# A change to a kernel

A Trainium2 kernel in raw Bass. Each change is traced through the code before it is run; then its result is given, and at the end why.

## The inputs

From the reference program:

~~~python
D_MODEL = 1024
BATCH = 1
SEQ = 512
DEPTH = 2
MEM_LEN = 256
N_BRANCH = 4
CHUNK = 64
EPS = 1e-6
MLSTM_HEADS = 4
MLSTM_HD = D_MODEL // (N_BRANCH * MLSTM_HEADS)
MLSTM_W = MLSTM_HEADS * MLSTM_HD
CONV_WIDTH = 4
GLA_HEADS = 4
GLA_DK = D_MODEL // (2 * N_BRANCH * GLA_HEADS)
GLA_DV = D_MODEL // (N_BRANCH * GLA_HEADS)
GLA_QK_W = GLA_HEADS * GLA_DK
GLA_V_W = GLA_HEADS * GLA_DV
GLA_RANK = 16
GLA_TAU = 16.0
S5_GROUP = 16
S5_GROUPS = D_MODEL // (N_BRANCH * S5_GROUP)
S5_W = S5_GROUPS * S5_GROUP
S5_STATE = 64
S5_DT_MIN = 0.001
S5_DT_MAX = 0.1
HGRN_HEADS = 4
HGRN_DK = D_MODEL // (N_BRANCH * HGRN_HEADS)
HGRN_W = HGRN_HEADS * HGRN_DK
XATTN_HEADS = 4
XATTN_HD = D_MODEL // XATTN_HEADS
MLP_HIDDEN = 4 * D_MODEL
MIX_SPLIT_WIDTHS = (
    MLSTM_W, MLSTM_W, MLSTM_W, MLSTM_HEADS, MLSTM_HEADS, MLSTM_W,
    GLA_QK_W, GLA_QK_W, GLA_V_W, GLA_RANK, GLA_V_W,
    S5_W,
    HGRN_W, HGRN_W, HGRN_W, HGRN_W,
    N_BRANCH * D_MODEL,
)
~~~

The reference program's inputs, by name, type and shape:

~~~text
x: float32 [1, 512, 1024]
mem: float32 [1, 256, 1024]
norm_mix: float32 [2, 1024]
w_in: float32 [2, 1024, 7192]
mlstm_conv_w: float32 [2, 4, 512]
mlstm_conv_b: float32 [2, 512]
mlstm_i_bias: float32 [2, 4]
mlstm_f_bias: float32 [2, 4]
mlstm_norm: float32 [2, 256]
gla_w_a2: float32 [2, 16, 128]
gla_b_a: float32 [2, 128]
gla_norm: float32 [2, 256]
s5_lam_re: float32 [2, 16, 64]
s5_lam_im: float32 [2, 16, 64]
s5_b_re: float32 [2, 16, 64, 16]
s5_b_im: float32 [2, 16, 64, 16]
s5_c_re: float32 [2, 16, 16, 64]
s5_c_im: float32 [2, 16, 16, 64]
s5_d: float32 [2, 16, 16]
s5_log_step: float32 [2, 16]
s5_w_glu: float32 [2, 256, 512]
s5_b_glu: float32 [2, 512]
hgrn_lb_logits: float32 [2, 256]
hgrn_norm: float32 [2, 256]
w_branch: float32 [2, 4, 256, 1024]
w_out: float32 [2, 1024, 1024]
norm_xattn: float32 [2, 1024]
norm_mem: float32 [2, 1024]
xattn_w_q: float32 [2, 1024, 1024]
xattn_w_kv: float32 [2, 1024, 2048]
xattn_w_o: float32 [2, 1024, 1024]
norm_mlp: float32 [2, 1024]
mlp_w1: float32 [2, 1024, 4096]
mlp_w2: float32 [2, 4096, 1024]
norm_final: float32 [1024]
~~~

## The kernel

This version passes the check below. Parts that the changes do not touch are left out, as marked.

~~~python
from contextlib import ExitStack
import numpy as np
import concourse.bass as bass
from concourse import mybir
F32 = mybir.dt.float32
F32R = mybir.dt.float32r
I32 = mybir.dt.int32
ALU = mybir.AluOpType
ACT = mybir.ActivationFunctionType
P = 128
D = 1024
KC = D // P
# ... lines 13 to 58 left out
    def put(name, a):
        at, n = CCOL[name]
        c[:a.shape[0], at:at + n] = a
    r = np.arange(P)
    put("ident", np.eye(P, dtype=np.float32))
    put("head_mean", (r[:, None] // HD == r[None, :] // HD).astype(np.float32) / HD)
    put("mean", np.full((P, P), 1.0 / D, np.float32))
    put("ones", np.ones((P, 64), np.float32))
    t = np.arange(CH)
    put("neg", np.where(r[:, None] % CH <= t[None, :], 0.0, NEG).astype(np.float32))
    put("reset", np.broadcast_to((np.arange(SEQ) % CH != 0).astype(np.float32), (P, SEQ)))
    pair = np.zeros((4, 2, P), np.float32)
    head = np.zeros((4, 4, 64), np.float32)
    for h in range(4):
        pair[h, h // 2, 64 * (h % 2):64 * (h % 2) + 64] = 1.0
        head[h, h, :] = 1.0
    put("pair_sel", np.concatenate([pair.reshape(4, 256), np.zeros((28, 256)), pair.reshape(4, 256)]))
    put("head_sel", head.reshape(4, 256))
    put("parity", np.stack([(r // 16) % 2 == 0, (r // 16) % 2 == 1], 1).astype(np.float32))
    m = np.zeros((P, len(LEVELS), CH), np.int32)
    s = r[:, None] % CH
    tt = t[None, :]
    for n, w in enumerate(LEVELS):
        if w == 0:
            m[:, n] = s == tt
        else:
            m[:, n] = (s // (2 * w) == tt // (2 * w)) & (s % (2 * w) < w) & (tt % (2 * w) >= w)
    return c, m.reshape(P, -1)
def block_order():
    order = [(n, "full") for n in ("r_i", "g_v", "r_f", "r_q", "g_qk", "narrow", "g_r", "r_g", "gate3_0", "m_q", "m_k", "m_v", "m_o",
# ... lines 89 to 95 stand in the diff
        order += [(f"q{c}", "full"), (f"kv{4 + c}", "full")]
    order = [(n, "branch" if n.startswith("branch") else kind) for n, kind in order]
    order += [(f"o{c}", "full") for c in range(4)]
    ups, downs = [[(f"up{q}_{c}", "full") for c in range(4)] for q in range(4)], [
        [(f"down{q}_{c}", "full") for c in range(4)] for q in range(4)]
    order += ups[0] + ups[1] + downs[0] + ups[2] + downs[1] + ups[3] + downs[2] + downs[3]
    return order
BLOCKS = block_order()
BLOCK = {name: n for n, (name, _) in enumerate(BLOCKS)}
UNIT, UNITS = {}, []
for _name, _kind in BLOCKS:
    UNIT[_name] = len(UNITS)
    UNITS += [(_name, n) for n in range(4 if _kind == "full" else 1)]
NUNIT = len(UNITS)
RING = 9
UW = 2 * BW
LEAD = 5
NARROW = 80
U4_AFTER = [("branch0_1", 0), ("gate0_2", 0), ("gate0_2", 1), ("gate0_2", 2)]
def units_of(name):
    return 1 if name.startswith("branch") else 4
def is_last(u):
    name, part = UNITS[u]
    return part == units_of(name) - 1
ALL_UNITS = DEPTH * NUNIT
NBLOCK = len(BLOCKS)
INNER = [sum(not is_last(v % NUNIT) for v in range(u + 1)) for u in range(ALL_UNITS)]
COME = [16 * sum(3 if UNITS[v % NUNIT][0] == "narrow" else 1 for v in range(_u % RING, _u + 1, RING)) for _u in range(ALL_UNITS)]
PER_LAYER = dict(
    params_in=80, s5_u4_in=256, s5_wglu_in=16, attn_mem_base_in=16, ms_done=3, hg_scores=7, ga_done=1, hg_kt_done=2,
# ... lines 126 to 135 left out
    th_used=38, hg_diff=13, s5_prm=1, hg_picked=14, hg_x=6, hg_kdecay_ready=1, hg_state_ready=2, y_act=8, y_ready=8,
# ... lines 137 to 142 left out
def build(nc, ins, out):
# ... lines 144 to 149 left out
    with ctx:
# ... lines 151 to 173 left out
        R = lambda a, n=1: YR[:, 8 + a:8 + a + n, :]
# ... lines 175 to 188 left out
        def of_layer(s, count):
            return s, count + now[0] * PER_LAYER[s.name]
# ... lines 191 to 219 left out
        th_ready, th_used = sem("th_ready"), sem("th_used")
# ... lines 221 to 252 left out
            def slot(self, h):
                return (h % 2) * 2 + h // 2 if self.J == 2 else h
        hg = Mixer("hg", 2, HD, 4, 2, 6, 0, 8, 10, 14, 18, 20, 22, 10, 12, 1.0, 0.5, "hgrn_norm")
        gl = Mixer("gl", 1, GDK, 26, 27, 28, 32, 30, 10, 12, 14, 20, 22, 12, 10, 1.0 / 16.0, GDK ** -0.5, "gla_norm")
        CIN = YR[:, 8:8 + 5, :].rearrange("p a b -> p (a b)")[:, 0:4 * 515].rearrange("p (j t) -> p j t", j=4)
        MV = Rf(5, 2).rearrange("p (t c) -> p t c", t=TT)
        MO = [R(8)[:, 0, :], R(7)[:, 0, :]]
        MQK = [R(a)[:, 0, :] for a in (9, 0, 1, 2)]
        MTHG = [R(16 + j)[:, 0, :] for j in range(4)]
        MBD = Rf(14, 4).rearrange("p (h t s) -> p h t s", h=4, t=TT)
        MATT = Rf(18, 2).rearrange("p (b c) -> p b c", b=2)
        MKT = Rf(20, 2).rearrange("p (t j b v) -> p t j b v", t=TT, j=2, b=2)
        MS = [Rf(a, 2)[:, 0:7 * 128].rearrange("p (c v) -> p c v", c=7) for a in (22, 28)]
        MQT, MEM_E = R(10, 2), R(12, 2)
        MDA, MOO, MSQ = R(20, 2), R(18, 2), R(22, 2)
        MC = (HD ** -0.5) / 4.0
        MAW = Rf(32, 1)[:, 0:256].rearrange("p (t c) -> p t c", t=TT)
        MDEC = SM[:, 0:16].rearrange("p (j c) -> p j c", j=2)
        m_names = ("cin_ready", "cv_ready", "mth_ready", "a1", "v1", "aw_done", "rows_out",
                   "ib_done", "ib_ready", "mex_done", "mex_v", "mex_ready", "mqk_done", "matt_ready", "mbd_ready",
                   "mkt_done", "mkt_ready", "mkv_done", "ms_ready", "mo_done", "mh_ready", "stack_ready")
        ms = {n: sem("mlstm_" + n) for n in m_names}
        XP = Rf(0, 4).rearrange("p (r t u c) -> p r u t c", r=2, u=S5_T, t=8)
        CL = Rf(0, 4).rearrange("p (r j t c) -> p r j t c", r=2, j=S5_T, t=8)
        BT = Rf(8, 4).rearrange("p (t r s) -> p t r s", t=8, r=2)
        U4 = YR[:, 5:7, :].rearrange("p a b -> p (a b)").rearrange("p (t n) -> p t n", t=8)
        KTm = Rf(16, 2).rearrange("p (a u c) -> p a u c", a=2, u=S5_T)
        SW = [Rf(20 + 2 * n, 2).rearrange("p (t n) -> p t n", t=8) for n in range(2)]
        TB = [sb(f"s5_phases{n}", [P, 1024])[:, :].rearrange("p (t n) -> p t n", t=8) for n in range(2)]
        SZ = [Rf(4, 2), Rf(6, 2)]
        ST = [Rf(12, 2), Rf(14, 2), Rf(18, 2)]
# ... lines 284 to 290 stand in the diff
        PW = sb("s5_pw", [P, 2, S5_T + 1, 8])
        PS = sb("s5_small", [P, 24, 8])
        S5T = [sb("s5_tmp", [P, 32]), PS[:, 19:23, :].rearrange("p a b -> p (a b)")]
        s_names = ("prm", "sin_in", "sin_ready", "xp_zero", "xp_ready", "cp_ready", "ct_done", "ct_ready", "bt_done", "bt_ready", "kk_done", "kk_ready",
                   "cl_ready", "u_ready", "w_done", "u4_in", "x_ready", "y_done", "wglu_in", "ys_ready", "sq", "poly", "tanh",
                   "ge_ready", "glu_done", "val_ready")
        ss = {n: sem("s5_" + n) for n in s_names}
        MHhi = YS_R[:, 8:16, :]
        MHlo = YS_R[:, 16:24, :]
        MBASE = Rf(28, 4).rearrange("p (k m) -> p k m", k=KC)
        MMhi = YS_R[:, 28:32, :].rearrange("p a b -> p (a b)").rearrange("p (k m) -> p k m", k=KC)
        MMlo = YS_R[:, 32:36, :].rearrange("p a b -> p (a b)").rearrange("p (k m) -> p k m", k=KC)
        MMX = Rf(16, 4).rearrange("p (k m) -> p k m", k=KC)
        KTt = Rf(28, 4).rearrange("p (k m) -> p k m", k=KC)
        VM = YR[:, 0:4, :].rearrange("p a b -> p (a b)").rearrange("p (m c) -> p m c", m=2)
        PB = [Rf(0, 2).rearrange("p (t m) -> p t m", t=TT), Rf(2, 2).rearrange("p (t m) -> p t m", t=TT)]
        PTB = [R(4, 2), R(6, 2)]
        OThi, OTlo = YS_R[:, 16:24, :], YS_R[:, 24:32, :]
        RC, RN = SM[:, 24:28], SM[:, 28:32]
        AST = PS[:, 0:8, :].rearrange("p a b -> p (a b)").rearrange("p (n t) -> p n t", n=4)
        a_names = ("base_free", "mem_base_in", "mmx", "mm_hi", "mm_ready", "kt_ready", "vm_ready", "q_ready", "sc_done", "mx_ready", "p_exp", "p_ready",
                   "pt_done", "pt_ready", "o_done", "ohi_ready", "osplit_ready")
        at = {n: sem("attn_" + n) for n in a_names}
        def score_pair(h):
            return G[psum_set("o0")[0]] if h % 2 else M[0:2]
        def out_pair(h):
            return M[0:2] if h == 2 else G[psum_set("o1")[0]]
        APT = M[2:4]
        up_a, up_v, uphi, uplo = sem("up_relu"), sem("up_squared"), sem("up_hi"), sem("up_ready")
        FB = [G[(DEPTH * NBLOCK - 2) % 2], G[(DEPTH * NBLOCK - 1) % 2], M[0:2], M[2:4]]
        UPX = [TH[:, b, :] for b in range(2)]
# ... lines 322 to 326 left out
        block = ctx.enter_context(nc.Block())
        def chained(eng, chain):
            count = {}
            def do(ins, s=None):
                s = chain if s is None else s
                count[s.name] = count.get(s.name, 0) + 1
# ... lines 333 to 346 left out
        def _(sp):
# ... lines 348 to 390 left out
            for L in range(DEPTH):
                now[0] = L
                for unit, (name, part) in enumerate(UNITS):
                    u = L * NUNIT + unit
                    row = part * 2 * P
# ... lines 396 to 406 left out
                    elif name.startswith("gate"):
# ... lines 408 to 434 left out
                                     mem[0].rearrange("(t p) d -> p t d", p=P)).then_inc(p_rows, 16)
                        sp.dma_start(LM[:, :, :], level_masks.rearrange("p (l c) -> p l c", c=CH)).then_inc(p_rows, 16)
                        sp.wait_ge(p_pe, 1)
                        for _ in param_rows(0, p_rows):
                            pass
                        rows1 = param_rows(1, p_x[1])
                        sp.wait_ge(p_pe, 7)
                    if 9 <= u < 18:
                        for _ in range(3):
                            next(rows1, None)
                    if u == UNIT["gate3_0"]:
                        sp.wait_ge(p_act, 7)
                        sp.dma_start(mem_scratch, YR[:, 0:4, :].rearrange("p a b -> p (a b)")).then_inc(p_out, 16)
                    if unit == 10:
                        if L:
                            sp.wait_ge(ss["kk_done"], L * PER_LAYER["s5_kk_done"])
                        sp.dma_start(WA2[:, :], gla_w_a2[L]).then_inc(params_in, 16)
                        for r, (b, c) in enumerate(((s5_b_re, s5_c_re), (s5_b_im, s5_c_im))):
                            sp.dma_start(BRI[:, r, :, :], b[L].rearrange("(t a) q h -> (a q) t h", a=2)).then_inc(params_in, 16)
                            sp.dma_start(CRI[:, r, :, :], c[L].rearrange("(f g) h q -> (g h) f q", f=2)).then_inc(params_in, 16)
                    if (name, part) in U4_AFTER:
                        i4 = U4_AFTER.index((name, part))
                        if i4 == 0:
                            sp.wait_ge(*of_layer(ss["u_ready"], 2))
                            last_set, last_used = psum_set("branch1_3")
                            sp.wait_ge(gemm_done[last_set], 2 * last_used + 2)
                        for uu in range(S5_T):
                            j = S5_T - 1 - uu
                            src = UU[32 * i4:32 * i4 + 32, :, :].rearrange("p f (j n) -> p f j n", j=S5_T)[:, :, j, :]
                            sp.dma_start(U4[32 * uu:32 * uu + 32, i4::4, :], src).then_inc(ss["u4_in"], 16)
# ... lines 465 to 471 stand in the diff
            for t in range(TT):
                sp.wait_ge(f_act, 2 + t + 1)
                sp.wait_ge(f_vec, t + 1)
                sp.dma_start(out[0, t * P:(t + 1) * P, :], flat(R(2 * t, 2))).then_inc(p_out, 16)
            sp.wait_ge(p_out, 16 + 16 * TT)
        @block.gpsimd
        def _(pool):
            for u in range(ALL_UNITS):
                raw, hi, lo = unit_at(u)
                pool.wait_ge(split_hi, u + 1)
                half = raw.shape[-1] // 2
                pool.tensor_tensor(lo[:, 0:half], raw[:, 0:half], hi[:, 0:half].bitcast(F32), ALU.subtract)
                pool.tensor_tensor(lo[:, half:], raw[:, half:], hi[:, half:].bitcast(F32), ALU.subtract).then_inc(split_ready, 1)
        @block.tensor
        def _(pe):
            def mm(o, w, a, start=True, stop=True):
                return pe.matmul(o, w, a, start=start, stop=stop, skip_group_check=True)
            def parts(name, hi, lo, kind="fm", n=SEQ, ready=None, ready_at=0):
                s, used = psum_set(name)
                if used:
                    pe.wait_ge(gemm_free[s], 2 * used)
                u0, units, kcs = first_unit(name), units_of(name), 2
                for un in range(units):
                    u = u0 + un
                    wide = NARROW if kind == "narrow" else BW
                    w_at = lambda W, k, c, m: W[:, u % RING, k * wide + c:k * wide + c + m]
                    nt = {"fm": 2, "tm": n // P, "narrow": 1}[kind]
                    first = True
                    for reg in range(nt):
                        for k in range(kcs):
# ... lines 502 to 535 left out
            def some(block, n):
                for _ in range(n):
                    next(block)
            def rest(block):
                for _ in block:
                    pass
            def gemm(*args, **kind):
                rest(parts(*args, **kind))
# ... lines 544 to 591 left out
            def outputs(m):
                pe.wait_ge(*of_layer(m.s_ready, 2))
                for j in range(2):
                    for t in range(TT):
                        for a in range(2):
                            part = slice(64 * a, 64 * a + 64)
                            for h in (2 * j, 2 * j + 1):
                                rows = slice(64 * (h % 2), 64 * (h % 2) + 64)
                                at_ = m.slot(h) * 256 + t * CH
                                i = mm(M[2 * a + j][rows, t * CH:(t + 1) * CH], m.V[part, t, HD * h:HD * h + HD], m.att[part, at_:at_ + CH], start=t == 0, stop=False)
# ... lines 602 to 617 left out
            def gate_gemm(n, c):
                gemm(f"gate{n}_{c}", *H)
            def gate_parts(n, c):
                return parts(f"gate{n}_{c}", *H)
            def branch_gemm(n, c):
                if c == 0:
                    pe.wait_ge(*of_layer(y_ready, 2 * BRANCH_NO[n] + 2))
                y = YB[BRANCH_AT[n]]
                gemm(f"branch{n}_{c}", lambda k: y[0][:, k, :], lambda k: y[1][:, k, :])
# ... lines 627 to 655 left out
            for L in range(DEPTH):
                now[0] = L
                block = parts("r_i", *U, kind="tm", ready=u_ready)
                some(block, 2 if L else 1)
                if L == 0:
# ... lines 661 to 665 left out
                    rest(block)
# ... lines 667 to 669 left out
                rest(block)
# ... lines 671 to 685 left out
                some(block, 1)
# ... lines 687 to 689 left out
                rest(block)
# ... lines 691 to 693 left out
                some(block, 2)
                scores(hg, 2)
                rest(block)
                scores(hg, 3)
                block = gate_parts(3, 0)
                some(block, 2)
                scores(hg, 4)
                rest(block)
                scores(hg, 5)
                block = parts("m_q", *H)
                some(block, 2)
                scores(hg, 6)
                some(block, 1)
                decayed_keys(hg)
                rest(block)
                state_in(hg)
                block = parts("m_k", *H)
                some(block, 2)
                outputs(hg)
                some(block, 1)
                head_norm(0, hg.SQ)
                rest(block)
                scores(gl, 0)
                block = parts("m_v", *H, kind="tm")
                some(block, 3)
                scores(gl, 1)
                rest(block)
                block = parts("m_o", *H)
                some(block, 2)
                scores(gl, 2)
                rest(block)
                branch_gemm(3, 0)
                scores(gl, 3)
                block = gate_parts(3, 1)
                some(block, 3)
                scores(gl, 4)
                rest(block)
                branch_gemm(3, 1)
                block = gate_parts(3, 2)
                some(block, 1)
                scores(gl, 5)
                rest(block)
                scores(gl, 6)
                branch_gemm(3, 2)
                block = gate_parts(3, 3)
                decayed_keys(gl)
                some(block, 1)
                state_in(gl)
                rest(block)
                branch_gemm(3, 3)
                outputs(gl)
                block = parts("s_u", *H)
                some(block, 1)
                head_norm(1, gl.SQ)
                rest(block)
                gate_gemm(1, 0)
# ... lines 750 to 759 left out
                branch_gemm(1, 0)
                gate_gemm(1, 1)
# ... lines 762 to 776 left out
                branch_gemm(1, 1)
# ... lines 778 to 782 left out
                gate_gemm(1, 2)
# ... lines 784 to 796 left out
                branch_gemm(1, 2)
                gate_gemm(1, 3)
# ... lines 799 to 801 left out
                for part in (1, 0):
                    for j in range(2):
                        for t in range(TT):
                            for hp, rows in halves:
                                h = 2 * j + hp
                                w = MV[:, t, HD * h:HD * h + HD] if part == 0 else ones64
                                mm(M[2 * part + j][rows, t * P:(t + 1) * P], w, MBD[:, hp * 2 + j, t, :], start=t == 0, stop=False)
                    for j in range(2):
                        for c in range(1, NCH):
                            for hp, rows in halves:
                                i = mm(M[2 * part + j][rows, c * CH:(c + 1) * CH], MS[j][rows, c - 1, 64 * part:64 * part + 64],
                                       MQT[rows, j, c * CH:(c + 1) * CH], start=False, stop=True)
                        i.then_inc(ms["mo_done"], 1)
                branch_gemm(1, 3)
                gate_gemm(0, 0)
                head_norm(2, MSQ)
                gate_gemm(0, 1)
                branch_gemm(0, 0)
                pe.wait_ge(*of_layer(ss["cp_ready"], 2))
                for r in range(2):
                    for f in range(2):
                        i = pe.transpose(M[0][:, (2 * r + f) * P:(2 * r + f + 1) * P], R(24 + r)[:, 0, f * P:(f + 1) * P], ident)
                i.then_inc(ss["ct_done"], 1)
                pe.wait_ge(*of_layer(head_rs, 12))
                for n in range(4):
                    r, t0 = n // 2, 4 * (n % 2)
                    pe.wait_ge(*of_layer(ss["xp_ready"], r + 1))
                    if n >= 3:
                        pe.wait_ge(*of_layer(ss["bt_ready"], n - 2))
                    for t in range(4):
                        i = pe.transpose(M[1 + n % 3][:, t * P:(t + 1) * P], flat(XP[:, r, :, t0 + t, :]), ident)
                    i.then_inc(ss["bt_done"], 1)
                pe.wait_ge(*of_layer(ss["ct_ready"], 1))
                kk = M[0][:, 0:256].rearrange("p (f u c) -> p f u c", f=2, u=S5_T)
                for f in range(2):
                    for u in range(S5_T):
                        for i4 in range(4):
                            t = 4 * f + i4
                            for r in range(2):
                                i = mm(kk[32 * i4:32 * i4 + 32, f, u, :], XP[:, r, u, t, :], CT[:, r, 32 * t:32 * t + 32],
                                       start=r == 0, stop=r == 1)
# ... lines 843 to 849 stand in the diff
                pe.wait_ge(*of_layer(ss["u4_in"], 16 * 16))
                un = UU[:, :, :].rearrange("p f (j n) -> p f j n", j=S5_T)
                for t in range(8):
                    for r in range(2):
                        at_ = (2 * (t // 4) + r) * S5_N
                        for a in range(2):
# ... lines 856 to 865 stand in the diff
                    for d in range(S5_T):
                        mm(M[f][:, d * S5_N:512], KTm[:, f, d, :], flat(un[:, f, 0:S5_T - d, :]), start=d == 0, stop=False)
                    for j in range(S5_T):
                        for i4 in range(4):
                            t = 4 * f + i4
                            for r in range(2):
# ... lines 872 to 889 stand in the diff
                for c in range(4):
                    gemm(f"kv{c}", *mmin, n=MEM, ready=at["mm_ready"] if c == 0 else None)
                def attn_scores(h):
                    pe.wait_ge(*of_layer(at["q_ready"], 8 if h else 2))
                    if h >= 2:
                        pe.wait_ge(*of_layer(at["p_exp"], 4 * (h - 1)))
                    for t in range(TT):
                        for k in range(2):
                            i = mm(score_pair(h)[t // 2][:, (t % 2) * 256:(t % 2) * 256 + 256], MG[:, 2 * h + k, t * P:(t + 1) * P],
                                   KTt[:, 2 * h + k, :], start=k == 0, stop=k == 1)
                    i.then_inc(at["sc_done"], 1)
                for c in range(4):
                    gemm(f"q{c}", *H, ready=h_ready if c == 0 else None, ready_at=8)
                    gemm(f"kv{4 + c}", *mmin, kind="tm", n=MEM)
                    if c == 0:
                        norm_tokens(1, M[3]).then_inc(ms_done, 1)
                    if c == 2:
                        pe.wait_ge(*of_layer(at["kt_ready"], 8))
                        attn_scores(0)
                def attn_transposes(h):
                    pe.wait_ge(*of_layer(at["p_ready"], 4 * h + 4))
                    if h:
                        pe.wait_ge(*of_layer(at["pt_ready"], 2 * h))
                    for m in range(2):
                        for t in range(TT):
                            i = pe.transpose(APT[m][:, t * P:(t + 1) * P], PB[h % 2][:, t, m * P:(m + 1) * P], ident)
                        i.then_inc(at["pt_done"], 1)
                def attn_out(h, k):
                    if k == 0:
                        pe.wait_ge(*of_layer(at["pt_ready"], 2 * h + 2))
# ... lines 920 to 983 left out
        def _(act):
# ... lines 985 to 993 left out
            def feed_past(name):
                feed(first_unit(name) + units_of(name) + LEAD)
            def square(n, k):
                if k == 1 and n == 1:
                    act.wait_ge(*of_layer(th_used, th_n[0]))
# ... lines 999 to 1001 left out
            def squares(n, gain):
                for k in range(KC):
                    feed_past((f"out{k // 2}", f"o{k // 2}", f"down3_{k // 2}")[n - 1])
# ... lines 1005 to 1025 left out
                for k in range(k0, k1):
                    feed(first_unit("g_v") + 4 + k)
                    act.wait_ge(*of_layer(hx_ready, k + 1))
                    do(act.activation(Hhi[:, k, :], TH[:, k % 2, :], ACT.Copy), hi_ready)
            def values_out(name, dst):
                for b, bank, free in banks(name):
                    for t in (2 * b, 2 * b + 1):
                        do(act.activation(dst[:, t, :], bank[:, (t % 2) * 256:(t % 2) * 256 + 256], ACT.Copy, scale=SM[:, 32 + t:33 + t]),
                           values_ready)
                    act.nop().then_inc(free, 1)
            def banks(name):
                s, used = psum_set(name)
                feed_past(name)
                for b in range(2):
                    act.wait_ge(gemm_done[s], 2 * used + b + 1)
                    yield b, G[s][b], gemm_free[s]
            th_n = [0]
            def tanh_out(name):
                s, used = psum_set(name)
                feed_past(name)
                for b in range(2):
                    act.wait_ge(gemm_done[s], 2 * used + b + 1)
                    if th_n[0] >= 2:
                        act.wait_ge(*of_layer(th_used, th_n[0] - 1))
                    do(act.activation(TH[:, b, :], G[s][b][:, :], ACT.Tanh, scale=0.5), th_ready)
                    th_n[0] += 1
            def gate(n, c):
                s, used = psum_set(f"gate{n}_{c}")
                feed_past(f"gate{n}_{c}")
                t = GATE_AHEAD.get((n, c), TH)
# ... lines 1056 to 1062 stand in the diff
            def level_exp(m, l):
                act.wait_ge(*of_layer(m.d_ready, 2 * l))
                do(act.activation(m.E[l % 2], m.E[l % 2], ACT.Exp, scale=m.gscale), m.e_ready)
            def decays(m):
                act.wait_ge(*of_layer(m.d_ready, 13))
                do(act.activation(m.E[0], m.E[0], ACT.Exp, scale=m.gscale), m.e_ready)
                do(act.activation(m.E[1], m.Gc, ACT.Exp, scale=m.gscale), m.e_ready)
            def kt_copy(m):
                for j in range(m.J):
                    act.wait_ge(*of_layer(m.kt_done, j + 1))
                    do(act.activation(m.KT[:, :, j * P:(j + 1) * P], M[j][:, :].rearrange("p (t c) -> p t c", t=TT), ACT.Copy), m.kt_ready)
            def head_out(m):
                for j in range(2):
                    act.wait_ge(*of_layer(m.o_done, j + 1))
                    for a in range(2):
                        chunks = lambda ap: ap[:, j, :].rearrange("p (t a c) -> p t a c", a=2, c=CH)[:, :, a, :]
                        bank = M[2 * a + j][:, 0:256].rearrange("p (t c) -> p t c", t=TT)
                        do(act.activation(chunks(m.O), bank, ACT.Copy, scale=m.oscale))
                        do(act.activation(chunks(m.SQ), bank, ACT.Square, scale=m.oscale), head_sq if a else None)
            def head_rstd(n, sq):
                act.preload_act_table_set(LOG_SET)
                for j in range(2):
                    act.wait_ge(*of_layer(head_ms, 2 * n + j + 1))
                    do(act.activation(sq[:, j, :], M[2 + j][:, :], ACT.Ln, bias=eps), head_rs)
                    do(act.activation(sq[:, j, :], sq[:, j, :], ACT.Exp, scale=-0.5), head_rs)
            def y_split(n):
                no = BRANCH_NO[n]
                for j in range(2):
                    act.wait_ge(*of_layer(y_act, 2 * no + j + 1))
                    do(act.activation(YB[BRANCH_AT[n]][0][:, j, :], YSRC[n][:, j, :], ACT.Copy, scale=0.5), y_hi)
            YSRC = {3: hg.O, 1: gl.O, 0: MOO, 2: YS}
# ... lines 1094 to 1113 left out
            for L in range(DEPTH):
                now[0] = L
                th_n[0] = 0
# ... lines 1117 to 1141 left out
                feed_past("r_q")
# ... lines 1143 to 1160 left out
                feed_past("narrow")
# ... lines 1162 to 1181 left out
                gate(3, 0)
# ... lines 1183 to 1193 left out
                feed_past("m_k")
# ... lines 1195 to 1214 left out
                gate(3, 1)
# ... lines 1216 to 1219 left out
                gate(3, 2)
                kt_copy(gl)
                gate(3, 3)
# ... lines 1223 to 1228 left out
                feed_past("s_u")
# ... lines 1230 to 1242 left out
                gate(1, 0)
# ... lines 1244 to 1249 left out
                gate(1, 1)
# ... lines 1251 to 1256 left out
                    do(act.activation(MBD[rows, :, :, 64 * a:64 * a + 64], av[rows], ACT.Copy))
                do(act.nop(), ms["mbd_ready"])
                gate(1, 2)
                gate(1, 3)
                for j in range(2):
                    act.wait_ge(*of_layer(ms["mo_done"], j + 1))
                    do(act.activation(MDA[:, j, :], M[2 + j][:, :], ACT.Abs, scale=MC), ms["rows_out"])
                act.wait_ge(*of_layer(ms["mo_done"], 4))
                for n in range(2):
                    do(act.activation(R(2 * n, 2), bc(reset, 1, 2), ACT.Copy, scale=0.0), ss["xp_zero"])
                for j in range(2):
                    act.wait_ge(*of_layer(ms["mh_ready"], j + 1))
                    do(act.activation(MSQ[:, j, :], MOO[:, j, :], ACT.Square), head_sq)
                gate(0, 0)
                head_rstd(2, MSQ)
                y_split(0)
                act.preload_act_table_set(EXP_SET)
                gate(0, 1)
                act.wait_ge(*of_layer(ss["ct_done"], 1))
                do(act.activation(CT[:, 0, :], M[0][:, 0:256], ACT.Copy))
                do(act.activation(CT[:, 1, :], M[0][:, 256:512], ACT.Copy, scale=-1.0), ss["ct_ready"])
                for n in range(4):
                    r, t0 = n // 2, 4 * (n % 2)
                    act.wait_ge(*of_layer(ss["bt_done"], n + 1))
                    do(act.activation(BT[:, t0:t0 + 4, r, :], M[1 + n % 3][:, :].rearrange("p (t c) -> p t c", t=4), ACT.Copy), ss["bt_ready"])
                gate(0, 2)
                act.wait_ge(*of_layer(ss["w_done"], 1))
                act.wait_ge(*of_layer(ss["cl_ready"], 1))
                for i4 in range(4):
                    for r in range(2):
                        src = M[i4][:, :].rearrange("p (f r n) -> p f r n", f=2, r=2)[:, :, r, :]
# ... lines 1288 to 1311 stand in the diff
                        do(act.activation(MHhi[:, k, :], MG[:, k, :], ACT.Copy, scale=0.5), mghi_ready)
                for k in range(KC):
                    act.wait_ge(*of_layer(at["mmx"], k + 1))
                    do(act.activation(MMhi[:, k, :], MMX[:, k, :], ACT.Copy), at["mm_hi"])
                def kv_copy(c):
                    for b, bank, free in banks(f"kv{c}"):
                        if c < 4:
                            do(act.activation(KTt[:, 2 * c + b, :], bank[:, 0:MEM], ACT.Copy), at["kt_ready"])
                        else:
                            do(act.activation(VM[:, b, (c - 4) * BW:(c - 3) * BW], bank[:, 0:BW], ACT.Copy), at["vm_ready"])
                        act.nop().then_inc(free, 1)
                squares(1, "norm_xattn")
                act.wait_ge(*of_layer(at["mm_ready"], 8))
                for c in range(4):
                    kv_copy(c)
                def exponentials(h, ts=range(TT)):
                    if h >= 2:
                        act.wait_ge(*of_layer(at["pt_done"], 2 * (h - 1)))
                    act.wait_ge(*of_layer(at["mx_ready"], h + 1))
                    for t in ts:
                        do(act.activation(PB[h % 2][:, t, :], score_pair(h)[t // 2][:, (t % 2) * 256:(t % 2) * 256 + 256], ACT.Exp,
                                          scale=RC[:, t:t + 1], bias=AST[:, 1, h * 4 + t:h * 4 + t + 1],
                                          accum_out=AST[:, 2, h * 4 + t:h * 4 + t + 1]), at["p_exp"])
                for c in range(4):
                    for b, bank, free in banks(f"q{c}"):
                        do(act.activation(MG[:, 2 * c + b, :], bank[:, :], ACT.Copy), at["q_ready"])
                        act.nop().then_inc(free, 1)
                    if c == 3:
                        exponentials(0)
                    kv_copy(4 + c)
# ... lines 1342 to 1364 left out
                feed_past("up0_0")
                factors(2)
                n = 0
                for q in range(4):
                    for c in range(4):
                        feed_past(f"up{q}_{c}")
# ... lines 1371 to 1396 left out
        def _(dve):
# ... lines 1398 to 1426 left out
            th_n = [0]
            def gate_out(name, dst, s=None):
                st, used = psum_set(name)
                for b in range(2):
                    th_n[0] += 1
                    dve.wait_ge(*of_layer(th_ready, th_n[0]))
                    stt(dst[:, b, :], TH[:, b, :], 1.0, G[st][b][:, :], ALU.add, ALU.mult, th_used)
                    dve.nop().then_inc(gemm_free[st], 1)
            def merge(n, c):
                s, used = psum_set(f"branch{n}_{c}")
                for b in range(2):
                    th_n[0] += 1
                    dve.wait_ge(*of_layer(th_ready, th_n[0]))
                    dve.wait_ge(gemm_done[s], 2 * used + b + 1)
                    k = 2 * c + b
                    if n == 3:
                        stt(MG[:, k, :], TH[:, b, :], 1.0, G[s][b][:, :], ALU.add, ALU.mult, th_used)
                        dve.nop().then_inc(gemm_free[s], 1)
                    else:
                        t = GATE_AHEAD.get((n, c), TH)
                        stt(t[:, b, :], t[:, b, :], 1.0, G[s][b][:, :], ALU.add, ALU.mult)
                        dve.nop().then_inc(gemm_free[s], 1)
                        tt(MG[:, k, :], MG[:, k, :], t[:, b, :], ALU.add, th_used)
# ... lines 1450 to 1499 left out
            def branch_out(n, o, rs, order, gain, gate):
                for j in range(2):
                    dve.wait_ge(*of_layer(head_rs, 4 * order + 2 * j + 2))
                    stt(o[:, j, :], o[:, j, :], col(gain, j), rs[:, j, :], ALU.mult, ALU.mult)
                    gate(j)
# ... lines 1505 to 1534 left out
            for L in range(DEPTH):
                now[0] = L
                th_n[0] = 0
# ... lines 1538 to 1637 left out
                merge(3, 0)
# ... lines 1639 to 1651 left out
                merge(3, 1)
# ... lines 1653 to 1656 left out
                merge(3, 2)
# ... lines 1658 to 1662 left out
                merge(3, 3)
# ... lines 1664 to 1725 left out
                merge(1, 0)
# ... lines 1727 to 1741 left out
                merge(1, 1)
# ... lines 1743 to 1765 left out
                merge(1, 2)
# ... lines 1767 to 1780 left out
                merge(1, 3)
# ... lines 1782 to 1790 left out
                    for a in range(2):
                        rows = slice(64 * a, 64 * a + 64)
                        tt(XP[rows, r, :, :, 16 * a:16 * a + 16], four[0][rows], four[1][rows], op, ss["xp_ready"] if a else None)
                merge(0, 0)
                do(dve.memset(KTm.rearrange("p a u c -> p (a u c)"), 0.0))
                dve.wait_ge(*of_layer(ss["kk_done"], 1))
                kk = M[0][:, 0:256].rearrange("p (f u c) -> p f u c", f=2, u=S5_T)
                for i4 in range(4):
                    rows = slice(32 * i4, 32 * i4 + 32)
                    do(dve.tensor_copy(KTm[rows, :, :, 32 * i4:32 * i4 + 32], kk[rows]), ss["kk_ready"])
                merge(0, 1)
                t1, t2 = (a.rearrange("p (j t c) -> p j t c", j=S5_T, t=8) for a in T4)
                pj = lambda n: PW[:, n, 1:S5_T + 1, :].unsqueeze(3).to_broadcast([P, S5_T, 8, 32])
                cx = lambda n: CT[:, n, :].rearrange("p (t c) -> p t c", t=8).unsqueeze(1).to_broadcast([P, S5_T, 8, 32])
                tt(t1, pj(0), cx(0), ALU.mult)
                tt(t2, pj(1), cx(1), ALU.mult)
                tt(CL[:, 0], t1, t2, ALU.add)
                tt(t1, pj(0), cx(1), ALU.mult)
                tt(t2, pj(1), cx(0), ALU.mult)
                tt(CL[:, 1], t1, t2, ALU.subtract, ss["cl_ready"])
                rr = ST[2].rearrange("p (t n) -> p t n", t=8)
                do(dve.tensor_copy(rr, PS[:, 8 + S5_T, :].unsqueeze(2).to_broadcast([P, 8, S5_N])))
                do(dve.memset(rr[:, :, 0:1], 0.0))
                merge(0, 2)
                dve.wait_ge(*of_layer(ss["ct_ready"], 2))
                w3 = lambda ap: ap.rearrange("p (t n) -> p t n", t=8)
                a0, a1 = w3(ST[0]), w3(ST[1])
                tt(a0, TB[0], SW[0], ALU.mult)
                tt(a1, TB[1], SW[1], ALU.mult)
                tt(w3(SZ[0]), a0, a1, ALU.add)
# ... lines 1821 to 1830 stand in the diff
                    uf = UU[:, f, :].rearrange("p (j n) -> p j n", j=S5_T)
                    stt(ys, uf, col("s5_d", f), M[f][:, :].rearrange("p (j n) -> p j n", j=S5_T), ALU.mult, ALU.add, ss["ys_ready"])
                for f in range(2):
                    dve.wait_ge(*of_layer(ss["sq"], f + 1))
                    ts(GE[:, f, :], GE[:, f, :], 0.044715, 1.0, ALU.mult, ALU.add)
                    tt(GE[:, f, :], GE[:, f, :], YS[:, f, :], ALU.mult, ss["poly"])
                do(dve.tensor_scalar(SM[:, 48:50], PTA[:, now[0], PROW["s5_b_glu"] + 2:PROW["s5_b_glu"] + 4], 0.5, None, ALU.mult))
                for f in range(2):
                    dve.wait_ge(*of_layer(ss["tanh"], f + 1))
                    stt(GE[:, f, :], GE[:, f, :], 1.0, YS[:, f, :], ALU.add, ALU.mult, ss["ge_ready"])
                for j in range(2):
                    dve.wait_ge(*of_layer(ss["val_ready"], j + 1))
                    stt(YS[:, j, :], R(24 + j)[:, 0, :], 1.0, R(28 + j)[:, 0, :], ALU.add, ALU.mult, y_act)
                do(dve.nop(), at["base_free"])
                y_low(2, YS)
                def merged_low(c):
                    for k in (2 * c, 2 * c + 1):
                        dve.wait_ge(*of_layer(mghi_ready, k + 1))
                        stt(MHlo[:, k, :], MG[:, k, :], 0.5, MHhi[:, k, :].bitcast(F32), ALU.mult, ALU.subtract, mgs_ready)
                for c in range(4):
                    s, used = psum_set(f"branch2_{c}")
                    for b in range(2):
                        th_n[0] += 1
                        dve.wait_ge(*of_layer(th_ready, th_n[0]))
                        dve.wait_ge(gemm_done[s], 2 * used + b + 1)
                        k = 2 * c + b
                        t = GATE_AHEAD.get((2, c), TH)
                        stt(t[:, b, :], t[:, b, :], 1.0, G[s][b][:, :], ALU.add, ALU.mult)
                        dve.nop().then_inc(gemm_free[s], 1)
                        tt(MG[:, k, :], MG[:, k, :], t[:, b, :], ALU.add, mg_ready)
                        do(dve.nop(), th_used)
# ... lines 1862 to 1980 left out
~~~

## The check

Each version is built for the chip and then run in the instruction-level simulator with its race detector on. The run must end, and the outputs must be finite and agree with the reference within bounds. A version can fail by a data race, a semaphore race, a deadlock, NaN or inf, wrong values, a read of memory that it has not written, or a refusal by the build. The simulator fills memory that was never written with NaN and refuses most reads of bytes that still belong to an earlier tile.

## Change 1, to the kernel above

~~~diff
--- before.py
+++ after.py
@@ -89,7 +89,7 @@
                                    "branch3_0", "gate3_1", "branch3_1", "gate3_2", "branch3_2", "gate3_3", "branch3_3", "s_u")]
     order += [(f"{what}1_{c}", "full") for c in range(4) for what in ("gate", "branch")]
     order += [(n, "full") for n in ("gate0_0", "gate0_1", "branch0_0", "branch0_1", "gate0_2", "branch0_2", "gate0_3", "branch0_3",
-                                    "gate2_0", "gate2_1", "gate2_2", "branch2_0", "branch2_1", "branch2_2", "gate2_3", "branch2_3")]
+                                    "gate2_0", "gate2_1", "gate2_2", "gate2_3", "branch2_0", "branch2_1", "branch2_2", "branch2_3")]
     order += [(f"out{c}", "full") for c in range(4)]
     order += [(f"kv{c}", "full") for c in range(4)]
     for c in range(4):
@@ -284,7 +284,7 @@
         SX = [Rf(28 + 2 * n, 2).rearrange("p (t n) -> p t n", t=8) for n in range(2)]
         UU = R(26, 2)
         T4 = [Rf(20, 2), Rf(28, 2)]
-        GATE_AHEAD = {(2, 1): R(10, 2), (2, 2): R(12, 2), (0, 1): R(30, 2)}
+        GATE_AHEAD = {(2, 1): R(10, 2), (2, 2): R(12, 2), (2, 3): R(14, 2), (0, 1): R(30, 2)}
         WGLU = Rf(8, 2).rearrange("p (k c) -> p k c", k=2)
         YS, GE = R(20, 2), R(22, 2)
         CT = YR[:, 4, :].rearrange("p (r c) -> p r c", r=2)
@@ -465,7 +465,7 @@
                     if name == "branch0_3":
                         sp.wait_ge(*of_layer(ss["w_done"], 1))
                         sp.dma_start(WGLU, s5_w_glu[L].rearrange("(k p) c -> p k c", p=P)).then_inc(ss["wglu_in"], 16)
-                    if (name, part) == ("gate2_3", 3):
+                    if (name, part) == ("branch2_3", 0):
                         sp.wait_ge(p_out, 16)
                         sp.wait_ge(*of_layer(at["base_free"], 1))
                         sp.dma_start(Rf(28, 4), mem_scratch).then_inc(at["mem_base_in"], 16)
@@ -843,7 +843,8 @@
                     if f == 0:
                         branch_gemm(0, 1)
                 i.then_inc(ss["kk_done"], 1)
-                gate_gemm(0, 2)
+                block = gate_parts(0, 2)
+                some(block, 2)
                 pe.wait_ge(*of_layer(ss["u_ready"], 2))
                 pe.wait_ge(*of_layer(ss["bt_ready"], 4))
                 pe.wait_ge(*of_layer(ss["kk_ready"], 4))
@@ -856,10 +857,12 @@
                             half = slice(64 * a, 64 * a + 64)
                             i = mm(M[t % 4][half, at_:at_ + S5_N], BT[:, t, r, half], U4[:, t, :])
                 i.then_inc(ss["w_done"], 1)
+                rest(block)
                 branch_gemm(0, 2)
                 gate_gemm(0, 3)
                 branch_gemm(0, 3)
                 gate_gemm(2, 0)
+                gate_gemm(2, 1)
                 pe.wait_ge(*of_layer(ss["cl_ready"], 1))
                 pe.wait_ge(*of_layer(ss["x_ready"], 1))
                 for f in range(2):
@@ -872,18 +875,16 @@
                                 i = mm(M[f][32 * i4:32 * i4 + 32, j * S5_N + 1:(j + 1) * S5_N], CL[:, r, j, t, :], SX[r][:, t, 0:S5_N - 1],
                                        start=False, stop=r == 1)
                     i.then_inc(ss["y_done"], 1)
-                gate_gemm(2, 1)
+                gate_gemm(2, 2)
                 pe.wait_ge(*of_layer(ss["wglu_in"], 16))
                 pe.wait_ge(*of_layer(ss["ge_ready"], 2))
                 for n in range(4):
                     for k in range(2):
                         i = mm(M[n][:, :], WGLU[:, k, n * P:(n + 1) * P], GE[:, k, :], start=k == 0, stop=k == 1)
                     i.then_inc(ss["glu_done"], 1)
-                gate_gemm(2, 2)
-                for c in range(3):
+                gate_gemm(2, 3)
+                for c in range(4):
                     branch_gemm(2, c)
-                gate_gemm(2, 3)
-                branch_gemm(2, 3)
                 for c in range(4):
                     gemm(f"out{c}", lambda k: MHhi[:, k, :], lambda k: MHlo[:, k, :], ready=mgs_ready if c == 0 else None)
                 mmin = (lambda k: MMhi[:, k, :], lambda k: MMlo[:, k, :])
@@ -1056,7 +1057,7 @@
                 for b in range(2):
                     act.wait_ge(gemm_done[s], 2 * used + b + 1)
                     if t is TH:
-                        act.wait_ge(*of_layer(th_used, th_n[0] - {(2, 3): 5, (0, 2): 3}.get((n, c), 1)))
+                        act.wait_ge(*of_layer(th_used, th_n[0] - {(0, 2): 3}.get((n, c), 1)))
                     do(act.activation(t[:, b, :], G[s][b][:, :], ACT.Tanh, scale=0.5), th_ready)
                     act.nop().then_inc(gemm_free[s], 1)
                     th_n[0] += 1
@@ -1288,24 +1289,22 @@
                         do(act.activation(SW[r][:, i4::4, :], src, ACT.Copy), ss["ct_ready"] if (i4, r) == (3, 1) else None)
                 gate(0, 3)
                 gate(2, 0)
+                gate(2, 1)
                 for f in range(2):
                     act.wait_ge(*of_layer(ss["ys_ready"], f + 1))
                     do(act.activation(GE[:, f, :], YS[:, f, :], ACT.Square), ss["sq"])
                 for f in range(2):
                     act.wait_ge(*of_layer(ss["poly"], f + 1))
                     do(act.activation(GE[:, f, :], GE[:, f, :], ACT.Tanh, scale=float(np.sqrt(2.0 / np.pi))), ss["tanh"])
-                gate(2, 1)
+                gate(2, 2)
                 for j in range(2):
                     act.wait_ge(*of_layer(ss["glu_done"], 3 + j))
                     do(act.activation(R(24 + j)[:, 0, :], M[2 + j][:, :], ACT.Tanh, scale=0.25, bias=SM[:, 48 + j:49 + j]))
                     do(act.activation(R(28 + j)[:, 0, :], M[j][:, :], ACT.Identity, scale=0.5, bias=col("s5_b_glu", j)), ss["val_ready"])
                 y_split(2)
-                gate(2, 2)
+                gate(2, 3)
                 for c in range(4):
-                    if c == 3:
-                        gate(2, c)
-                    else:
-                        feed_past(f"branch2_{c}")
+                    feed_past(f"branch2_{c}")
                     for b in range(2):
                         k = 2 * c + b
                         act.wait_ge(*of_layer(mg_ready, k + 1))
@@ -1821,10 +1820,10 @@
                 tt(a0, TB[0], SW[1], ALU.mult)
                 tt(a1, TB[1], SW[0], ALU.mult)
                 tt(w3(SZ[1]), a0, a1, ALU.subtract)
+                merge(0, 3)
                 for r in range(2):
                     do(dve.tensor_tensor_scan(SZ[r], ST[2], SZ[r], 0.0, ALU.mult, ALU.add))
                 cmul(SX[0], SX[1], w3(SZ[0]), w3(SZ[1]), TB[0], TB[1], a0, a1, ss["x_ready"])
-                merge(0, 3)
                 for f in range(2):
                     dve.wait_ge(*of_layer(ss["y_done"], f + 1))
                     ys = YS[:, f, :].rearrange("p (n j) -> p j n", j=S5_T)
~~~

### Trace

1. The diff, hunk by hunk.
   - `block_order`: `gate2_3` moves ahead of `branch2_0..2`. This alters unit numbers, ring slots and G set parity.
   - `GATE_AHEAD` gains (2,3) at `R(14, 2)`, that is YR 22 and 23.
   - SP: the `mem_scratch` load into `Rf(28, 4)` moves from (`gate2_3`, 3) to (`branch2_3`, 0).
   - PE: `gate0_2` is split, two units before the S5 W matmuls into M and the rest after `w_done`.
   - PE: `gate2_1` moves before the y matmuls, `gate2_2` before GLU, `gate2_3` before all four branches.
   - ACT: the `th_used` exception for (2,3) goes.
   - ACT: `gate(2, 1..3)` move earlier, and the branch loop only feeds.
   - DVE: `merge(0, 3)` moves before the scans.

2. G sets. `FB` indexes G by block number mod 2, so sets alternate along the list. Call `gate2_0` block i. The new order is i+1 `gate2_1`, i+2 `gate2_2`, i+3 `gate2_3`, then i+4 to i+7 for `branch2_0..3`. PE issues them in that order, and ACT and DVE drain them in that order. The block count is unchanged, so `o0`, `o1` and `FB` keep their parity. Each block still gives two `gemm_free` increments, and PE waits `2 * used` before reusing a set, so counts from two blocks of one set cannot mix.

3. Does the early `gate2_1` wedge PE? Its set was last held by `branch0_3` (i-1), freed by `merge(0, 3)`. Had that merge stayed behind `cmul`, PE would still only depend on DVE going forward. In the new place it needs `gemm_done` of `branch0_3`, issued before `gate2_0`, and `th_ready` from `gate(0, 3)`. ACT reaches that gate after the SW copies, which need `w_done` and `cl_ready`. DVE gives `cl_ready` before `merge(0, 2)`. No arrow goes back to y, and `x_ready` follows on DVE after the merge.

4. The split of `gate0_2`. PE now waits for `bt_ready` 4, `kk_ready` 4 and `u4_in` 256 with only two units done. `bt_ready` comes from the ACT loop before `gate(0, 2)`. `kk_ready` comes after `merge(0, 0)`, whose `branch0_0` is finished, and before `merge(0, 1)`. Neither needs the end of `gate0_2`.

5. `u4_in` is the sharper question: the last four DMAs follow the SP turn of (`gate0_2`, 2). Counting back nine units from it: `gate0_2` 1, 0, `branch0_1`, `branch0_0`, `gate0_1` 3 to 0, then `gate0_0` part 3. That slot was consumed long before. The `i4 == 0` waits are `u_ready` and the end of `branch1_3`, both past. So 16 DMAs of 16 make 256 without PE moving.

6. Are units 0 and 1 split by then? `gate(0, 1)` calls `feed_past`, target `first_unit + 4 + 5`: offset 8 from `gate0_1` is `gate0_2` part 2. Both units are covered whether `feed` is inclusive or not. ACT then feeds within `gate(0, 2)` through about `gate0_3` part 3, whose slot holder is `branch0_1`, consumed. If one unit further were meant, the holder would be `gate0_2` part 0, which PE does before the pause.

7. PSUM during the pause: the gemm writes a G set, the W matmuls write M[0..3]. `kk` in M[0] is read out by `kk_ready` 4, and the transposes in M[1..3] by `bt_ready` 4; both waits stand before the matmuls. The Trainium skill's PSUM page says a starting matmul clears written bits only within its own bank and quadrants, so the half-open G accumulation survives.

8. TH counts. Let base be the count before `gate(0, 0)`. (0,2) waits base+1 and base+2, the reads of (0,0), since (0,1) lives in `R(30, 2)`. (0,3) waits base+5, base+6. (2,0) waits base+7, base+8, which are `merge(0, 3)`. (2,1), (2,2), (2,3) bypass TH, so dropping the entry with 5 removes a wait nothing needs. DVE consumes `th_ready` in the order 2_0..2_3, the order ACT raises it. The per-layer total of 38 is unaltered; `square` waits `th_n[0]` before TH is used again.

9. The new tile `R(14, 2)` equals `ST[1]`, that is `a1`. Its last printed S5 reader is `cmul`, before `x_ready`. `gate(2, 3)` sits after `y_split(2)`, which waits for `y_act`, raised by DVE far behind `cmul`. DVE reads through `t = GATE_AHEAD.get((2, c), TH)`, so the same name reaches the consumer. The definition of `YS_R` is left out; if it aliases YR, `MHlo` is YR 16 to 23 and k = 6, 7 land exactly on this tile. `merged_low(3)` waits `mghi_ready` 7 and 8, which need `mg_ready` from the last reads of the tile. Even under aliasing the overwrite comes after.

10. The earlier tiles. `R(10, 2)` was BT's upper half (`Rf(8, 4)`), read by the W matmuls; ACT has waited `w_done` before `gate(2, 1)`. WGLU fills only R(8) and R(9). `R(12, 2)` is `a0`, last read in `cmul`; `gate(2, 2)` follows the `poly` waits, and DVE raises `poly` after `cmul`. Both are ordered.

11. Feeding against the moved SP wait. SP stalls on `base_free` right after loading `branch2_3`. `base_free` needs ACT's GLU copies, so ACT must not feed beyond `branch2_3` first. `gate(2, 2)` feeds to offset 8, or 9 at most: `gate2_3` is 4 to 7, `branch2_0` 8, `branch2_1` 9, `branch2_3` 11. That stays short. `gate(2, 3)` feeds as far as `out0_0`, but after `y_split(2)`; the `base_free` nop stands directly behind the last `y_act`. In the ring, `branch2_3` replaces `gate2_2` part 2, which PE consumes before GLU, so the load is not stuck behind the branches.

12. The load into R(28..31) still waits `base_free`, which follows DVE's reads of `R(28 + j)`; the SX reads by PE precede `y_done`. The readers wait on `mem_base_in` in lines left out, and the increment is still 16 per layer since a branch has one unit, part 0.

13. The chain through the end: `gate2_2` waits set i, freed by `gate(2, 0)`; `gate2_3` waits `gate(2, 1)`; `branch2_0` waits `gate(2, 2)`; `branch2_1` waits `gate(2, 3)`, which needs only `y_act` and `gemm_done`. `branch2_2` waits DVE's reads of `branch2_0`. All of these point backwards in every queue.

14. Moved `merge(0, 3)` touches TH, MG and its G set, while its neighbours use SZ and ST. No bytes are shared with the scans or `cmul`.

15. Weighing: no printed path gives a race, a cycle or a stale read. The riskiest new access is `gate(2, 3)` writing `R(14, 2)`, closed by ACT's wait on `y_act` in `y_split(2)` ahead and `mghi_ready` behind. What remains open is an unseen user of R(14). The forecast is a pass.

Verdict before the run: it passes the check (chance of passing: 87 in 100).

### Result

The version passed the check. It also gave the right result on a Trainium2 chip.

## Why change 1 passed

A near version deadlocked:

~~~text
DeadlockException: Deadlock detected!
simulate(): machine quiescent with 20 timeline(s) still parked — deadlock:
  core 0 I-16589: parked on SemWait { wait: SyncWait { sync_type: semaphore, id: 117, ant_name: Some("raw_in2"), wait_mode: sem_ge_imm, wait_value: Some(272), wait_reg: None }, receive_overhead_ns: 8 }
  core 0 I-1935: parked on SemWait { wait: SyncWait { sync_type: semaphore, id: 124, ant_name: Some("split_hi"), wait_mode: sem_ge_imm, wait_value: Some(129), wait_reg: None }, receive_overhead_ns: 35 }
[cut]
~~~

From that version to this one:

~~~diff
--- before.py
+++ after.py
@@ -466,5 +466,5 @@
                         sp.wait_ge(*of_layer(ss["w_done"], 1))
                         sp.dma_start(WGLU, s5_w_glu[L].rearrange("(k p) c -> p k c", p=P)).then_inc(ss["wglu_in"], 16)
-                    if (name, part) == ("gate2_3", 3):
+                    if (name, part) == ("branch2_3", 0):
                         sp.wait_ge(p_out, 16)
                         sp.wait_ge(*of_layer(at["base_free"], 1))
~~~

The easiest place to break is the SP wait on `base_free`, which holds back every later weight load. In the new order `gate2_2` is units 120 to 123 of layer 0, `gate2_3` 124 to 127, `branch2_0` 128 and `branch2_3` 131.

ACT runs `gate(2, 2)` before the GLU copies. Its `feed_past` target is 120 + 4 + `LEAD` = 129, so units through 128 must arrive. Only after that come `val_ready`, DVE's `y_act` and then `do(dve.nop(), at["base_free"])`.

The near version waited at `("gate2_3", 3)`, unit 127. `branch2_0` then could not come until `base_free`, and `base_free` could not come until ACT passed that feed. The message fits: slot 2 holds 128 (128 mod 9 = 2), and `COME` there is 15 loads plus 2 extra for a narrow unit, times 16, which is 272. Pool, at `split_hi` 129, lacks the same unit. That I-16589 is ACT's feed is likely; the body of `feed` is left out.

`("branch2_3", 0)` lets 128 to 131 load first. `gate(2, 3)`, which feeds through 132, stands after `y_split(2)`. The rule comes from the code: a load needed to reach an increment must not queue behind a wait on it.

The trace in hindsight. The forecast was right. Step 11 decided it: its offsets (`branch2_0` 8, `branch2_3` 11) are correct, and offset 8 is the unit on which the near version hung. Step 13 is false where it says `gate(2, 3)` "needs only y_act and gemm_done": its `feed_past` reaches unit 132, `out0_0`, so it also needs SP past `p_out` and `base_free`. That closes no cycle, since `base_free` follows `y_act` on DVE. Step 11's "right after loading branch2_3" rests on left-out lines, as do step 2's set alternation and step 9's alias of `YS_R`. The pass settles the open doubt about another user of `R(14, 2)` for the simulator; the chip's correct result is separate evidence.

To carry over. When blocks are reordered in a shared load queue, recompute how far each feeder prefetches before the increment that a wait in that queue needs, and check that the wait stands behind every unit so required.
